# A change to a kernel

A Trainium2 kernel in raw Bass. Each change is traced through the code before it is run; then its result is given, and at the end why.

## The inputs

From the reference program:

~~~python
D_MODEL = 1024
BATCH = 1
SEQ = 1024
DEPTH = 1
DEC_BATCH = 8
DEC_SEQ = 4
PAST_LEN = 8192
PAGE_SIZE = 128
D_A = D_MODEL // 2
H_A = 4
DK = D_A // H_A
DV = D_A // H_A
D_B = D_MODEL - D_A
POOL_WINDOWS = (2, 4, 8, 16)
POOL_GROUP = D_B // len(POOL_WINDOWS)
POOL_HIST = max(POOL_WINDOWS) - 1
D_MIX = D_A + D_B
D_IN = 4 * D_A + D_B
CHUNK = 64
N_EXPERTS = 32
TOP_K = 4
D_FF = 1024
SWIGLU_LIMIT = 7.0
SWIGLU_ALPHA = 1.702
EPS = 1e-6
kernel_name = "hymba_hgrn2_pool_moe_adaln_step"
_drawn_inputs = setup_inputs
def setup_inputs(seed: int = 0) -> dict:
    key = jax.random.key(seed)
    ks = jax.random.split(key, 24)
    f32 = jnp.float32
    nrm = lambda k, shp, s: jax.random.normal(k, shp, f32) * s
    return {
        "x_prompt": nrm(ks[0], (BATCH, SEQ, D_MODEL), 1.0),
        "x_sample": nrm(ks[1], (DEC_BATCH, DEC_SEQ, D_MODEL), 1.0),
        "state_hgrn": nrm(ks[2], (DEPTH, DEC_BATCH, H_A, DK, DV), 0.5),
        "state_pool": nrm(ks[3], (DEPTH, DEC_BATCH, POOL_HIST, D_B), 1.0),
        "c_prompt": nrm(ks[4], (BATCH, D_MODEL), 1.0),
        "c_sample": nrm(ks[5], (DEC_BATCH, D_MODEL), 1.0),
        "w_ada": nrm(ks[6], (DEPTH, D_MODEL, 6 * D_MODEL), 0.5 * D_MODEL ** -0.5),
        "b_ada": nrm(ks[7], (DEPTH, 6 * D_MODEL), 0.02),
        "norm1": 1.0 + nrm(ks[8], (DEPTH, D_MODEL), 0.02),
        "norm2": 1.0 + nrm(ks[9], (DEPTH, D_MODEL), 0.02),
        "w_in": nrm(ks[10], (DEPTH, D_MODEL, D_IN), D_MODEL ** -0.5),
        "lower_bounds": nrm(ks[11], (DEPTH + 1, D_A), 0.5),
        "hgrn_norm": 1.0 + nrm(ks[12], (DEPTH, H_A, DV), 0.02),
        "w_pool": nrm(ks[13], (DEPTH, len(POOL_WINDOWS), POOL_GROUP, POOL_GROUP), POOL_GROUP ** -0.5),
        "pool_scale": 1.0 + nrm(ks[14], (DEPTH, D_B), 0.1),
        "w_out": nrm(ks[15], (DEPTH, D_MIX, D_MODEL), D_MIX ** -0.5),
        "w_router": nrm(ks[16], (DEPTH, D_MODEL, N_EXPERTS), D_MODEL ** -0.5),
        "b_router": nrm(ks[17], (DEPTH, N_EXPERTS), 0.01),
        "w_gu": nrm(ks[18], (DEPTH, N_EXPERTS, D_MODEL, 2 * D_FF), D_MODEL ** -0.5),
        "b_gu": nrm(ks[19], (DEPTH, N_EXPERTS, 2 * D_FF), 0.02),
        "w_down": nrm(ks[20], (DEPTH, N_EXPERTS, D_FF, D_MODEL), D_FF ** -0.5),
        "b_down": nrm(ks[21], (DEPTH, N_EXPERTS, D_MODEL), 0.02),
        "final_norm": 1.0 + nrm(ks[22], (D_MODEL,), 0.02),
    }
def setup_inputs(seed=0):
    import zlib
    import numpy as np
    out = dict(_drawn_inputs(seed))
    spreads = {}
    factors = {'norm1': 3.156,
     'norm2': 3.0,
     'hgrn_norm': 5.531,
     'b_router': 20.056,
     'b_gu': 8.0,
     'b_down': 42.403,
     'final_norm': 7.897}
    for name, (base, spread) in spreads.items():
        noise = np.random.default_rng([zlib.crc32(name.encode()), seed]).standard_normal(out[name].shape)
        drawn = base * np.exp(spread * noise) if base else spread * noise
        out[name] = __import__('jax').numpy.asarray(drawn.astype(out[name].dtype))
    for name, factor in factors.items():
        out[name] = (out[name] * factor).astype(out[name].dtype)
    return out
~~~

## The kernel

This version passes the check below. Parts that the changes do not touch are left out, as marked.

~~~python
from contextlib import ExitStack
import concourse.bass as bass
from concourse import mybir
F32 = mybir.dt.float32
F32R = mybir.dt.float32r
BF16 = mybir.dt.bfloat16
I32 = mybir.dt.int32
U32 = mybir.dt.uint32
ALU = mybir.AluOpType
ACT = mybir.ActivationFunctionType
AX = mybir.AxisListType.X
P = 128
D = 1024
KT = D // P
H = 4
# ... lines 16 to 20 left out
NB, TS = 8, 4
NS = NB * TS
TILES = NTOK // P
NT = NTOK + NS
NC = 1 + NB
MODS = 6
SH1, SC1, G1, SH2, SC2, G2 = range(MODS)
E = 32
TOPK = 4
FF = 1024
# ... lines 31 to 34 left out
ITEM = P
TAILS = (32, 64)
TAIL = max(TAILS)
# ... lines 38 to 46 left out
CHUNKS = TILES // 2
USLOTS = 3
STEPS = 12
# ... lines 50 to 65 left out
def mixing(nc, a, scratch, out, keep):
    s = Signals(nc, "mix")
    with ExitStack() as ctx:
        def sb(name, shape, dt=F32):
            return ctx.enter_context(nc.sbuf_tensor(name, shape, dt))
        pdense, ident = keep["pdense"], keep["ident"]
        ada_w, fq = keep["ada_w"], keep["fq"]
        w_out, spare = keep["w_out"], keep["spare"]
# ... lines 74 to 79 left out
        small = sb("small", [P, P])
# ... lines 81 to 85 left out
        ones = sb("ones", [P, P])
# ... lines 87 to 91 left out
        iota_e = sb("iota_e", [P, E])
        iota_i = sb("iota_i", [P, E], I32)
        entries = sb("entries", [P, TILES + 1], I32)
        slot0 = sb("slot0", [P, E])
# ... lines 96 to 107 left out
        hot, hotp = hots[:, 0:TOPK * E], hots[:, TOPK * E:2 * TOPK * E]
# ... lines 109 to 114 left out
        ic = sb("ic", [P, 16])
        tab_f = sb("tab_f", [ITEMS + 2, 3], I32)
        region0 = sb("region0", [P, E])
        STARTS = -(-(NT - TAIL) // ITEM)
        starts = sb("starts", [P, STARTS])
        iota_pi = sb("iota_pi", [P, 1], I32)
        iota_p = sb("iota_p", [P, 1])
        ramp = sb("ramp", [P, RAMP], I32)
        ss_s, rs_s = sb("ss_s", [NS, 8]), sb("rs_s", [NS, 8])
        with ExitStack() as early:
            def at_first(name, shape, dt=F32):
                return early.enter_context(nc.sbuf_tensor(name, shape, dt))
# ... lines 127 to 129 left out
        with ExitStack() as ahead:
            def at_ahead(name, shape, dt=F32):
                return ahead.enter_context(nc.sbuf_tensor(name, shape, dt))
# ... lines 133 to 156 left out
        im = {n: f[:, j * E:(j + 1) * E] for j, n in enumerate(("m", "t", "cum", "le", "lem", "hot"))}
# ... lines 158 to 173 left out
        c9, sig = x1buf[0:NC, :], hTf[0:NC, :]
        T0, T1, L0, L1, X0, X1, X2, X3 = (ctx.enter_context(nc.psum_tensor(n, [P, 512], F32))
# ... lines 176 to 182 left out
        sample = {**quarters(1, 0, ("f", "q", "k", "lf")), **quarters(1, 1, ("b", "eb", "dk", "kend")),
# ... lines 184 to 193 left out
        S0 = w_i[:, :, :].rearrange("p b (h v) -> p b h v", h=H)
        Vz = w_g[0:NS, :, :]
        Qz = w_v[:, 0:2, :].rearrange("p a (c b t) -> p a c b t", c=2, b=NB)
        hist = w_v[0:NB * HIST, 2, :]
# ... lines 198 to 200 left out
        junk_s = h[0:NS, :].rearrange("p (k n) -> p k n", k=2)
        NV = H * NB * (HIST + TS)
# ... lines 203 to 209 stand in the diff
        u_ps = (L0, L1, X0, X1)
        def chunk_of(n):
# ... lines 212 to 222 left out
        def _(sp):
# ... lines 224 to 342 left out
            sp.dma_start(sample["f"], scratch["fqs"][0]).then_inc(s["fs_in"], 16)
            sp.dma_start(sample["q"], scratch["fqs"][1]).then_inc(s["fs_in"], 16)
            sp.wait_ge(s["g_mm"], t + 1)
            sp.dma_start(hT[:, 0:KT * NS], scratch["hTs"]).then_inc(s["hT_in"], 16)
            def rows_in_s(dst, m):
                for j in range(NB):
                    sp.dma_start(dst[j * TS:(j + 1) * TS, :, :], mod[1 + j:2 + j, m * D:(m + 1) * D].rearrange("o (k n) -> o k n", k=2).broadcast_to([TS, 2, HW])).then_inc(s["rows_s"], 16)
# ... lines 350 to 355 left out
            for j in range(NB):
                sp.dma_start(S0[:, j, :, :], a["state_hgrn"][0, j].rearrange("h k v -> k h v")).then_inc(s["s0_in"], 16)
            sp.dma_start(norm2_s, a["norm2"].rearrange("o (k n) -> o k n", k=2).broadcast_to([NS, 2, HW])).then_inc(s["rows_s"], 16)
# ... lines 359 to 362 left out
            sp.dma_start(out["H_s"][0, :, 0:HIST - TS, :], a["state_pool"][0, :, TS:HIST, :]).then_inc(s["st_out"], 16)
# ... lines 364 to 400 stand in the diff
        def _(pe):
# ... lines 402 to 425 left out
            def block_fq(n):
                c, panel, m = n // (2 * H), n // H % 2, n % H
                N, bank, tiles = width(c), u_ps[n % 4], 2 * c + 2 + (c == CHUNKS - 1)
# ... lines 429 to 449 left out
            def rows(bank, w, src, name):
# ... lines 451 to 453 left out
            def level(t, T, j):
# ... lines 455 to 467 left out
                for m in range(H):
                    left, right = (u["k"], u["q"]) if j == 0 else (xl, xl)
# ... lines 470 to 490 left out
            def project_sample(bank, w):
                for kt in range(KT):
                    for g in range(H):
                        last = pe.matmul(bank[g * NS:(g + 1) * NS, 0:P], hT[:, kt * NS:(kt + 1) * NS], w[:, kt, g * P:(g + 1) * P],
# ... lines 495 to 501 stand in the diff
                pe.wait_ge(s["lvl_s"], levels)
                pe.wait_ge(s["Qz"], 1)
                pe.wait_ge(s["s0_in"], 16 * NB)
                for j in range(NB):
                    for m in range(H):
                        pe.matmul(T1[m * NS:(m + 1) * NS, 0:P], Qz[:, m // 2, m % 2, j, :], S0[:, j, m, :], start=(j == 0), stop=False)
                for m in range(H):
                    last = pe.matmul(T1[m * NS:(m + 1) * NS, 0:P], sample["A"][0:NS, m * NS:(m + 1) * NS], sample["v"][0:NS, m * P:(m + 1) * P],
                                     start=False, stop=True)
                last.then_inc(s["o_mm"], 1)
            def states_sample(t, first, end):
                pe.wait_ge(s["kT"], t + 1)
# ... lines 514 to 521 stand in the diff
            def pooling(t, T):
                pe.wait_ge(s["w_small"], 48)
                pe.wait_ge(s["pool_d"], t + 1)
                for m in range(H):
                    last = pe.matmul(X2[:, m * T:(m + 1) * T], w_pool[:, m, :], of(T)["pw"][0][:, m * T:(m + 1) * T], start=True, stop=True)
# ... lines 527 to 532 left out
            def project_out(t, quarter):
                n, bank = quarter // 4, (X0, X1)[quarter // 4]
                if quarter == 0:
                    pe.wait_ge(s["oT"], t + 1)
                    pe.wait_ge(s["pool_y"], t + 1)
                    pe.wait_ge(s["w_out"], 16)
# ... lines 539 to 573 left out
            def tile(t, back):
# ... lines 575 to 593 left out
                if back == 2:
                    pe.wait_ge(s["x1"], t)
                    rank(t - 2, P, X1)
                pe.wait_ge(s["vx"], t + 2)
                rows(X3, w_g, hT, "g_mm")
# ... lines 599 to 602 left out
            pe.wait_ge(s["ident"], 1)
# ... lines 604 to 612 stand in the diff
                if p:
# ... lines 614 to 665 left out
            turn(X2, "v_mm")
            project_sample(T1, w_g)
            rank(t - 2, P, T0)
            level(t, P, 5)
            project_out(t - 1, 5)
            pe.wait_ge(s["hist_in"], 16)
# ... lines 672 to 678 stand in the diff
            level(u, NS, 0)
# ... lines 680 to 682 left out
            transpose_k(t, P, T0)
            mix(t, P, LV)
# ... lines 685 to 691 stand in the diff
            transpose_k(u, NS, X3)
            pe.wait_ge(s["x1"], t)
# ... lines 694 to 706 left out
            rank(t - 1, P, X3)
# ... lines 708 to 722 stand in the diff
            route_rows(u, NS)
# ... lines 724 to 733 stand in the diff
        def _(act):
# ... lines 735 to 738 left out
            def load_row(dst, m, name):
                act.dma_start(dst[:, :], mod[0:1, m * D:(m + 1) * D].broadcast_to([P, D])).then_inc(s[name], 16)
# ... lines 741 to 747 left out
            def norm_in_sample():
                act.wait_ge(s["rows_n"], 16 * (2 + NB))
# ... lines 750 to 753 left out
            def split_weights(panel):
                raw = (w_v, w_i)[panel]
# ... lines 756 to 774 left out
            def gate_fq(n):
                N = width(n // (2 * H))
# ... lines 777 to 799 left out
            def keep_v(t):
                act.wait_ge(s["v_mm"], t + 1)
                act.wait_ge(s["carried"], t + 1)
# ... lines 803 to 815 stand in the diff
                for m in range(H):
                    last = act.activation(sample["v"][0:NS, m * P:(m + 1) * P], X3[m * NS:(m + 1) * NS, 0:P], ACT.Copy)
# ... lines 818 to 823 left out
            def keep_i(t):
                act.wait_ge(s["i_mm"], t + 1)
                act.activation(v[:, :], X2[:, :], ACT.Copy).then_inc(s["v"], 1)
# ... lines 827 to 829 left out
            def k_rows(t, T, bank):
                act.wait_ge(s["kT_ps"], t + 1)
                act.activation(of(T)["kT"][0:T, :], bank[0:T, :], ACT.Copy).then_inc(s["kT"], 1)
# ... lines 833 to 952 left out
            soften(t - 1, P)
# ... lines 954 to 963 stand in the diff
            soften(t, P)
# ... lines 965 to 967 left out
            act.dma_start(keep["idx"][:, :], scratch["slots"][0:P, :]).then_inc(s["idx_in"], 16)
            for g in range(P // TAIL):
                act.dma_start(keep["idx_u"][g * TAIL:(g + 1) * TAIL, :], scratch["slots"][P:P + TAIL, :]).then_inc(s["idx_in"], 16)
            act.wait_ge(s["idx_in"], 16 * (1 + P // TAIL))
        @block.vector
        def _(dve):
# ... lines 974 to 1012 left out
            def split_weights(panel):
                raw = (w_v, w_i)[panel]
# ... lines 1015 to 1053 left out
            def border(t, T, i, B):
                n, u = H * T, of(T)
                left, right, border = halves(u["b"][:, 0:n], B)
# ... lines 1057 to 1121 left out
                dve.tensor_tensor(xr_s, xr_s, h2_s, ALU.add).then_inc(s["x1"], 1)
# ... lines 1123 to 1133 left out
            def add_state(j):
                dve.wait_ge(s["S_dec"], j + 1)
                dve.wait_ge(s["S_s_mm"], j + 1)
                rows = S0[:, j, :, :].rearrange("p h v -> p (h v)")
                dve.tensor_tensor(rows, rows, state_ps[j][:, :], ALU.add).then_inc(s["S_s"], 1)
# ... lines 1139 to 1160 left out
                dve.tensor_scalar(topf[0:T, :], topi[0:T, :], 0.0, None, ALU.add).then_inc(s["rt"], 1)
# ... lines 1162 to 1172 left out
                dve.tensor_scalar(sm[0:T, 8:12], sm[0:T, 1:5], sm[0:T, 6:7], None, ALU.mult).then_inc(s["rt"], 1)
# ... lines 1174 to 1179 left out
                dve.tensor_reduce(pos[0:T, :], hotp[0:T, :].rearrange("p (c e) -> p e c", c=TOPK), AX, ALU.add).then_inc(s["rt"], 1)
                dve.wait_ge(s["rt"], done + 8)
                dve.tensor_copy(pd, pos[0:T, :].unsqueeze(1)).then_inc(s["rt"], 1)
# ... lines 1183 to 1186 left out
                dve.tensor_tensor(pos[0:T, :], bank[0:T, 0:E], slot0[0:T, :], ALU.add).then_inc(s["rt"], 1)
# ... lines 1188 to 1192 left out
                dve.tensor_reduce(slotf[0:T, :], hot[0:T, :].rearrange("p (c e) -> p c e", c=TOPK), AX, ALU.add).then_inc(s["rt"], 1)
# ... lines 1194 to 1246 left out
            dve.memset(first_row[0:1, :], 1.0).then_inc(s["cT0"], 1)
# ... lines 1248 to 1257 stand in the diff
            dve.wait_ge(s["c_sig"], 2)
# ... lines 1259 to 1268 left out
            dve.wait_ge(s["cnt"], 1)
# ... lines 1270 to 1343 left out
            add_state(1)
            weigh(t, P)
            place(t, P, X3)
            add_state(2)
            logits(u, T)
            choose(u, T)
# ... lines 1350 to 1404 stand in the diff
                w = ap.rearrange("p (j two c) -> p j two c", two=2, c=B)
# ... lines 1406 to 1628 left out
            for j in range(NB):
                last_of = sample["eb"].rearrange("p (m b t) -> p b m t", m=H, b=NB)[:, j, :, TS - 1:TS]
                pool.tensor_tensor(S0[:, j, :, :], S0[:, j, :, :], last_of.broadcast_to([P, H, P]), ALU.mult).then_inc(s["S_dec"], 1)
# ... lines 1632 to 1641 left out
            pool.wait_ge(s["idx_in"], 16 * (1 + P // TAIL))
# ... lines 1643 to 1645 left out
            pool.indirect_dma_start(h[:, :], None, scratch["h2"][:, :], bass.IndirectOffsetOnAxis(ap=keep["idx"][:, 0:1], axis=0)).then_inc(keep["xg_in"], 16)
            pool.indirect_dma_start(mul2[0:TAIL, :], None, scratch["h2"][:, :],
                                    bass.IndirectOffsetOnAxis(ap=keep["idx_u"][0:TAIL, 0:1], axis=0)).then_inc(keep["xg_t_in"], 16)
    s.clear()
# ... lines 1650 to 1655 stand in the diff
    FREED = [max(ORDER.index((kt, 1)), *(q for q, kts in TAILED.items() if kt in kts)) + 1 for kt in range(KT)]
    DN = KT // 2
    with ExitStack() as ctx:
        def sb(name, shape, dt=F32):
            return ctx.enter_context(nc.sbuf_tensor(name, shape, dt))
        def ps(name):
            return ctx.enter_context(nc.psum_tensor(name, [P, 512], F32))
        raw = [w[:, 2 * c:2 * c + 2, :] for w in (keep["w_out"], keep["spare"]) for c in range(KT // 2)] + [sb(f"raw{c}", [P, 2, 1024]) for c in range(KT, KT + DN)]
        hi = [sb(f"hi{j}", [P, 2, 512], F32R) for j in range(RING)]
        lo = [sb(f"lo{j}", [P, 2, 512], F32R) for j in range(RING)]
        table = sb("table", [1, (ITEMS + 2) * 3], I32)
        identm = keep["ident"]
# ... lines 1668 to 1680 left out
        xs_t = sb("xs_t", [P, KT * TAIL])
        xg = keep["h"]
        xs = sb("xs", [P, KT, 2, P], F32R)
        sig, pair = sb("sigm", [P, 512]), sb("pair", [P, FF])
# ... lines 1685 to 1690 left out
        py = [ps("py0"), ps("py1")]
# ... lines 1692 to 1695 left out
        ALL = TILES + 1
        tiles = [(t, NS if t == TILES else P) for t in range(ALL)]
        pdense = keep["pdense"]
        late = [raw[c][:, half, :] for c in range(RING // 2, KT + DN) for half in range(2)]
        early = [raw[c][:, half, :] for c in range(RING // 2) for half in range(2)]
        x1 = late[0:ALL]
        gate2, fnorm, gate2_s, bdown = late[ALL], late[ALL + 1], late[ALL + 2], late[ALL + 3]
# ... lines 1703 to 1709 stand in the diff
        z = [py, pg[0], pg[1], pt]
# ... lines 1711 to 1758 left out
        @block.sync
# ... lines 1760 to 1766 stand in the diff
                    dst, src = raw[c][:, :, :].rearrange("p u n -> p (u n)"), gu_view[bass.ds(e, 1), c].rearrange("o p n -> (o p) n")
                else:
                    dst, src = raw[c][:, :, :], dn_view[bass.ds(e, 1), :, 2 * (c - KT):2 * (c - KT) + 2, :].rearrange("o p k n -> (o p) k n")
                sp.dma_start(dst, src).then_inc(s[f"raw{c}"], 16)
# ... lines 1771 to 1795 left out
            def rows_of(k):
                if k < ALL:
                    t, T = tiles[k]
                    sp.dma_start(x1[t][0:T, :], scratch["x1"][t * P:t * P + T, :]).then_inc(s[f"x1{t}"], 16)
                elif k == ALL:
                    sp.dma_start(gate2, scratch["mod"][0:1, G2 * D:].broadcast_to([P, D])).then_inc(s["rows"], 16)
                elif k == ALL + 1:
                    sp.dma_start(fnorm, a["final_norm"].unsqueeze(0).broadcast_to([P, D])).then_inc(s["rows"], 16)
                elif k == ALL + 2:
# ... lines 1805 to 1811 stand in the diff
                if t == FIRST:
                    sp.wait_ge(s["act_end"], 1)
                    sp.wait_ge(s["dve_end"], 1)
                sp.dma_start(acc[t][0:T, :], scratch["acc"][t * P:t * P + T, :]).then_inc(s[f"acc{t}"], 16)
            for t, T in tiles:
                sp.wait_ge(s["res"], t + 1)
                dst = out["y_s"].rearrange("b t d -> (b t) d") if t == TILES else out["y_p"][0, t * P:(t + 1) * P, :]
# ... lines 1819 to 1824 stand in the diff
                first = field(pool, item, 2, SLOTS - ITEM - TAIL)
                pool.dma_start(idx[:, :], scratch["slots"][bass.ds(first, P), :]).then_inc(s["idx"], 16)
                for T, rows in zip(TAILS, (idx_t, idx_u)):
                    for g in range(P // T):
                        pool.dma_start(rows[g * T:(g + 1) * T, :], scratch["slots"][bass.ds(first + P, T), :]).then_inc(s["idx"], 16)
# ... lines 1830 to 1834 left out
            def gather_tail():
                pool.indirect_dma_start(xg_t[:, :], None, scratch["h2"][:, :],
                                        bass.IndirectOffsetOnAxis(ap=idx_u[0:TAIL, 0:1], axis=0)).then_inc(s["xg_t"], 16)
# ... lines 1838 to 1879 left out
            def item(i, tail):
                with pool.If(field(pool, i + 1, 0, IDLE) < IDLE):
                    scatter(i, tail, "y_out", False)
# ... lines 1883 to 1888 stand in the diff
                if half == 0:
                    pe.wait_ge(s["xg"], item * 16 + 16)
                elif bank is pt[1]:
                    pe.wait_ge(s["xlo"], item * 2 + 1)
                for c in range(4):
                    last = pe.transpose(bank[:, c * P:(c + 1) * P], xg[:, (half * 4 + c) * P:(half * 4 + c + 1) * P], identm[:, :])
# ... lines 1895 to 2027 left out
            def run_in(count):
                for k in range(count):
                    pe.matmul(pg[k % 2][1][:, 0:P], identm[:, :], identm[:, :], start=True, stop=True)
# ... lines 2031 to 2034 left out
            pe.wait_ge(s["b_in"], 16)
# ... lines 2036 to 2042 stand in the diff
                pe.wait_ge(s[f"x1{t}"], 16)
                if t == 0:
# ... lines 2045 to 2050 stand in the diff
                    pe.wait_ge(s["sum"], t - 3)
                for c in range(2):
# ... lines 2053 to 2062 stand in the diff
                residual_rows(*tiles[t])
                bias_rows(*tiles[t - 1])
            bias_rows(*tiles[TILES - 1])
            pe.wait_ge(s["sum"], TILES - 3)
            bias_rows(*tiles[TILES])
        @block.scalar
        def _(act):
            def split_hi(i, q):
                act.wait_ge(s[f"raw{chunk(q % GRAINS)}"], (i + q // GRAINS) * 16 + 16)
                if q >= RING:
                    wait_used(act, i, q - RING)
                act.activation(hi[q % RING][:, :, :], grain(q % GRAINS), ACT.Copy).then_inc(s["hi"], 1)
            def rows_hi(item, half, bank=pt[1]):
                act.wait_ge(s["x_ps"], item * 2 + half + 1)
                act.activation(xs[:, half * 4:half * 4 + 4, 0, :], bank[:, :].rearrange("p (k t) -> p k t", k=4), ACT.Copy).then_inc(s["xhi"], 1)
            def squash(i, b):
                act.wait_ge(s["gate"], i * 2 + b + 1)
                act.activation(sig[:, :], gate[:, :], ACT.Sigmoid, scale=ALPHA).then_inc(s["sig"], 1)
# ... lines 2081 to 2083 left out
            def item(i, tail):
# ... lines 2085 to 2120 left out
                act.activation(y[:, 0:512], py[0][:, :], ACT.Copy).then_inc(s["y0"], 1)
                act.wait_ge(s["y_mm1"], i + 1)
                act.activation(y[:, 512:1024], py[1][:, :], ACT.Copy).then_inc(s["y1"], 1)
# ... lines 2124 to 2132 left out
            for q in range(5, RING):
                split_hi(0, q)
# ... lines 2135 to 2144 stand in the diff
                act.activation(sq[0:T, :], acc[t][0:T, :], ACT.Square, accum_out=ss[0:T, t:t + 1]).then_inc(s["ss"], 1)
                act.wait_ge(s["ss"], t + 1)
                act.activation(r[0:T, t:t + 1], ss[0:T, t:t + 1], ACT.Sqrt, scale=1.0 / D, bias=eps[0:T, :]).then_inc(s["root"], 1)
        @block.vector
        def _(dve):
            def split_lo(i, q):
                dve.wait_ge(s["hi"], i * GRAINS + q + 1)
                dve.tensor_tensor(lo[q % RING][:, :, :], grain(q % GRAINS), hi[q % RING][:, :, :].bitcast(F32), ALU.subtract).then_inc(s["lo"], 1)
            def rows_lo(item, half, bank=pt[1]):
                dve.wait_ge(s["xhi"], item * 2 + half + 1)
                dve.tensor_tensor(xs[:, half * 4:half * 4 + 4, 1, :], bank[:, :].rearrange("p (k t) -> p k t", k=4),
                                  xs[:, half * 4:half * 4 + 4, 0, :].bitcast(F32), ALU.subtract).then_inc(s["xlo"], 1)
# ... lines 2157 to 2240 left out
            dve.wait_ge(s["table"], 16)
            per_class(dve, item, head, foot)
# ... lines 2243 to 2255 stand in the diff
                    cut = slice(c * 512, (c + 1) * 512)
                    last = dve.tensor_tensor(acc[t][0:T, cut], acc[t][0:T, cut], z[t % 4][c][0:T, :], ALU.add)
                last.then_inc(s["sum"], 1)
            def gated_sample(t, T):
                dve.wait_ge(s[f"acc{t}"], 16)
                dve.wait_ge(s["bias"], t + 1)
                for c in range(2):
                    cut = slice(c * 512, (c + 1) * 512)
                    last = dve.tensor_tensor(acc[t][0:T, cut], acc[t][0:T, cut], z[t % 4][c][0:T, :], ALU.add)
# ... lines 2265 to 2273 stand in the diff
                dve.reciprocal(r[0:T, t:t + 1], r[0:T, t:t + 1]).then_inc(s["r"], 1)
# ... lines 2275 to 2277 left out
                dve.scalar_tensor_tensor(out=res[t % 3][0:T, :], in0=acc[t][0:T, :], scalar=r[0:T, t:t + 1], in1=fnorm[0:T, :],
# ... lines 2279 to 2289 left out
def build(nc, a, out):
# ... lines 2291 to 2305 left out
    with ExitStack() as ctx:
        keep = {
            "pdense": ctx.enter_context(nc.sbuf_tensor("pdense", [P, TILES + 1, E], F32)),
            "ident": ctx.enter_context(nc.sbuf_tensor("ident", [P, P], F32)),
            "h": ctx.enter_context(nc.sbuf_tensor("h", [P, D], F32)),
# ... lines 2311 to 2316 stand in the diff
        with nc.sbuf_tensor("ada_w", [P, 4, KT, HW], F32) as ada_w:
            keep["ada_w"] = ada_w
        with nc.sbuf_tensor("fq", [P, 2, 2, KT, HW], F32R) as fq:
            keep["fq"] = fq
        for name in ("w_out", "spare"):
            keep[name] = ctx.enter_context(nc.sbuf_tensor(name, [P, KT, D], F32))
# ... lines 2323 to 2341 left out
~~~

## The check

Each version is built for the chip and then run in the instruction-level simulator with its race detector on. The run must end, and the outputs must be finite and agree with the reference within bounds. A version can fail by a data race, a semaphore race, a deadlock, NaN or inf, wrong values, a read of memory that it has not written, or a refusal by the build. The simulator fills memory that was never written with NaN and refuses most reads of bytes that still belong to an earlier tile.

## Change 1, to the kernel above

~~~diff
--- before.py
+++ after.py
@@ -203,7 +203,7 @@
         vxs = mul1[:, 0:NV].rearrange("p (h b t) -> p h b t", h=H, b=NB)
         vtc = mul1[:, NV:NV + H * NS]
         lvl_ps, lvl_ps_s = (L0, L1), (X3, T1)
-        state_ps = (X1, X2, X0, X1, X2, X0, X1, X2)
+        state_ps = (X1, X2, X0, L0, X1, X2, X0, L0)
         row_p, row_s = lf, b[0:NS, :]
         ada_ps = (L0, L1, X0, X1) + (X2,) * (BEFORE - EARLY) + (T1,) * (len(PANELS) - BEFORE)
         BLOCKS_FQ = 2 * H * CHUNKS
@@ -364,37 +364,46 @@
             sp.dma_start(out["S_p"][0, 0].rearrange("h k v -> k h v"), S[:, :].rearrange("p (h v) -> p h v", h=H)).then_inc(s["st_out"], 16)
             store_x1(t)
             sp.wait_ge(s["out_mm"], 2 * TILES + 2)
-            def first_weights(w, c):
-                sp.dma_start(w[:, 2 * c:2 * c + 2, :].rearrange("p u n -> p (u n)"),
-                             a["w_gu"][0, 0, (c + (w is spare) * KT // 2) * P:(c + 1 + (w is spare) * KT // 2) * P, :]).then_inc(s["first_in"], 16)
-            first_weights(w_out, 0)
+            def first_weights(c):
+                w = (w_out, spare)[c // (KT // 2)]
+                k = c % (KT // 2)
+                sp.dma_start(w[:, 2 * k:2 * k + 2, :].rearrange("p u n -> p (u n)"), a["w_gu"][0, 0, c * P:(c + 1) * P, :]).then_inc(s["first_in"] if w is w_out else keep["raw_in"][k], 16)
+            def store_state(j):
+                sp.wait_ge(s["S_s"], j + 1)
+                sp.dma_start(out["S_s"][0, j].rearrange("h k v -> k h v"), S0[:, j, :, :]).then_inc(keep["st_out"], 16)
+            first_weights(0)
             store_h2(t)
             for c in range(1, KT // 2):
-                first_weights(w_out, c)
+                first_weights(c)
             sp.wait_ge(s["x1"], TILES + 1)
             sp.dma_start(scratch["x1"][NTOK:NT, :].rearrange("r (k n) -> r k n", k=2), xr_s).then_inc(s["x1_out"], 16)
-            sp.wait_ge(s["vrow"], 1)
+            sp.wait_ge(s["kept"], 3)
             sp.dma_start(out["H_p"][0, 0], row_p[P - HIST:P, :]).then_inc(s["st_out"], 16)
-            sp.wait_ge(s["vrow"], 2)
+            sp.wait_ge(s["kept"], 4)
             for j in range(NB):
                 sp.dma_start(out["H_s"][0, j, HIST - TS:HIST, :], row_s[j * TS:(j + 1) * TS, :]).then_inc(s["st_out"], 16)
             sp.wait_ge(s["h2"], 2 * TILES + 2)
             sp.dma_start(scratch["h2"][NTOK:NT, :].rearrange("r (k n) -> r k n", k=2), h2_s).then_inc(s["h2_out"], 16)
-            for j in range(NB):
-                sp.wait_ge(s["S_s"], j + 1)
-                sp.dma_start(out["S_s"][0, j].rearrange("h k v -> k h v"), S0[:, j, :, :]).then_inc(s["st_out"], 16)
+            store_state(0)
             sp.wait_ge(s["h2_out"], 16 * (TILES + 2))
             sp.wait_ge(s["x1_out"], 16 * (TILES + 1))
             sp.wait_ge(s["h2T_ps"], 2 * TILES + 2)
-            sp.wait_ge(s["etop"], TILES + 1)
-            for c in range(KT // 2):
-                first_weights(spare, c)
+            for c in range(KT // 2, 3 * KT // 4):
+                first_weights(c)
+            for j in range(1, 3):
+                store_state(j)
             sp.wait_ge(s["items"], 1)
             sp.dma_start(scratch["table"], tab_f[:, :]).then_inc(s["tab_out"], 16)
+            sp.wait_ge(s["S_s_mm"], NB)
+            sp.wait_ge(s["etop"], TILES + 1)
+            for c in range(3 * KT // 4, KT):
+                first_weights(c)
+            for j in range(3, NB):
+                store_state(j)
             sp.wait_ge(s["tab_out"], 16)
-            sp.wait_ge(s["st_out"], 16 * (3 + 2 * NB))
+            sp.wait_ge(s["st_out"], 16 * (3 + NB))
             sp.wait_ge(s["zero_out"], 16 * -(-ROWS // P))
-            sp.wait_ge(s["first_in"], 16 * KT)
+            sp.wait_ge(s["first_in"], 16 * (KT // 2))
         LV = len(BLOCKS) + 1
         PRE = 2
         @block.tensor
@@ -495,7 +504,7 @@
                                          start=(kt == 0), stop=(kt == KT - 1))
                 last.then_inc(s["sam_mm"], 1)
             def turn(bank, name):
-                pe.wait_ge(s["row_s"], 1)
+                pe.wait_ge(s["kept"], 1)
                 pe.transpose(bank[:, 0:P], sample["row0"], ident[:, :]).then_inc(s[name], 1)
             def mix_sample(t, levels):
                 pe.wait_ge(s["v"], t + 1)
@@ -514,8 +523,10 @@
                 pe.wait_ge(s["Vz"], 1)
                 for j in range(first, end):
                     bank = state_ps[j]
-                    if j >= 3:
-                        pe.wait_ge(s["S_s"], j - 2)
+                    if j == 3:
+                        pe.wait_ge(s["x1"], t + 1)
+                    elif j > 3:
+                        pe.wait_ge(s["S_s"], j - 3)
                     for m in range(H):
                         last = pe.matmul(bank[:, m * P:(m + 1) * P], sample["kT"][0:NS, m * P:(m + 1) * P], Vz[:, j, m * P:(m + 1) * P], start=True, stop=True)
                     last.then_inc(s["S_s_mm"], 1)
@@ -604,9 +615,9 @@
             pe.wait_ge(s["c_silu"], 1)
             for kt in range(KT):
                 last = pe.transpose(T1[:, kt * NC:(kt + 1) * NC], sig[:, kt * P:(kt + 1) * P], ident[0:NC, 0:NC])
-            last.then_inc(s["cT_ps"], 1)
+            last.then_inc(s["begun_ps"], 1)
             pe.wait_ge(s["small_in"], 48)
-            pe.transpose(T0[:, 0:3 * H], small[0:3 * H, :], ident[0:3 * H, 0:3 * H]).then_inc(s["cols_ps"], 1)
+            pe.transpose(T0[:, 0:3 * H], small[0:3 * H, :], ident[0:3 * H, 0:3 * H]).then_inc(s["begun_ps"], 1)
             pe.wait_ge(s["cT"], 1)
             for p in range(EARLY):
                 ada(p)
@@ -672,7 +683,7 @@
             pe.wait_ge(s["v"], u + 1)
             for m in range(H):
                 last = pe.transpose(X3[:, m * NB * HIST:(m + 1) * NB * HIST], hist[:, m * P:(m + 1) * P], ident[0:NB * HIST, 0:NB * HIST])
-            last.then_inc(s["hist_ps"], 1)
+            last.then_inc(s["turned"], 1)
             level(t, P, 6)
             project_out(t - 1, 6)
             pe.wait_ge(s["vx"], u + 1)
@@ -685,7 +696,7 @@
             pe.wait_ge(s["gs"], u + 1)
             level(u, NS, 1)
             level(u, NS, 2)
-            pe.wait_ge(s["vtc"], 1)
+            pe.wait_ge(s["kept"], 2)
             pooling(t, P)
             mix_sample(u, len(BLOCKS_S) + 1)
             transpose_o(t, P)
@@ -708,15 +719,15 @@
             project_out_sample(u)
             for m in range(H):
                 last = pe.transpose(X2[:, m * P:(m + 1) * P], vx[:, m, HIST:HIST + P], ident[:, :])
-            last.then_inc(s["vrow_ps"], 1)
+            last.then_inc(s["turned"], 1)
             pe.wait_ge(s["x1"], u)
             for m in range(H):
                 last = pe.transpose(X0[0:NS, m * P:(m + 1) * P], vtc[:, m * NS:(m + 1) * NS], ident[:, :])
-            last.then_inc(s["vrow_ps"], 1)
+            last.then_inc(s["turned"], 1)
             states_sample(u, 0, 1)
             pe.wait_ge(s["lg"], t)
             route_rows(t, P)
-            pe.wait_ge(s["vrow"], 2)
+            pe.wait_ge(s["kept"], 4)
             states_sample(u, 1, 3)
             route_logits(t, P)
             pe.wait_ge(s["lg"], u)
@@ -724,10 +735,10 @@
             pe.wait_ge(s["rank_used"], t)
             rank(t, P, X3)
             route_logits(u, NS)
-            states_sample(u, 3, 5)
+            states_sample(u, 3, 6)
             pe.wait_ge(s["rank_used"], u)
             rank(u, NS, X3)
-            states_sample(u, 5, NB)
+            states_sample(u, 6, NB)
         def o_ps(T, m):
             return L0[0:T, m * P:(m + 1) * P] if T == P else T1[m * T:(m + 1) * T, 0:P]
         @block.scalar
@@ -803,13 +814,13 @@
                 act.activation(vx[:, :, HIST:HIST + P], X3[:, :].rearrange("p (h t) -> p h t", h=H), ACT.Copy).then_inc(s["vx"], 1)
             def keep_row():
                 act.wait_ge(s["sam_mm"], 1)
-                act.activation(sample["row0"], X2[:, 0:P], ACT.Copy).then_inc(s["row_s"], 1)
+                act.activation(sample["row0"], X2[:, 0:P], ACT.Copy).then_inc(s["kept"], 1)
             def keep_v_sample(t):
                 act.wait_ge(s["v_mm"], t + 1)
                 act.activation(vxs[:, :, :, HIST:HIST + TS], X2[:, 0:H * NS].rearrange("p (h b t) -> p h b t", h=H, b=NB), ACT.Copy)
-                act.activation(vtc, X2[:, 0:H * NS], ACT.Copy).then_inc(s["vtc"], 1)
+                act.activation(vtc, X2[:, 0:H * NS], ACT.Copy).then_inc(s["kept"], 1)
             def keep_hist():
-                act.wait_ge(s["hist_ps"], 1)
+                act.wait_ge(s["turned"], 1)
                 act.activation(vxs[:, :, :, 0:HIST], X3[:, 0:H * NB * HIST].rearrange("p (h b t) -> p h b t", h=H, b=NB), ACT.Copy).then_inc(s["vx"], 1)
             def keep_i_sample():
                 act.wait_ge(s["sam_mm"], 2)
@@ -954,10 +965,10 @@
             load_table(ACT.Sqrt)
             o_cols(u, T)
             norm_out(t, P)
-            act.wait_ge(s["vrow_ps"], 1)
-            act.activation(row_p[:, :], X2[:, :], ACT.Copy).then_inc(s["vrow"], 1)
-            act.wait_ge(s["vrow_ps"], 2)
-            act.activation(row_s, X0[0:NS, :], ACT.Copy).then_inc(s["vrow"], 1)
+            act.wait_ge(s["turned"], 2)
+            act.activation(row_p[:, :], X2[:, :], ACT.Copy).then_inc(s["kept"], 1)
+            act.wait_ge(s["turned"], 3)
+            act.activation(row_s, X0[0:NS, :], ACT.Copy).then_inc(s["kept"], 1)
             h2_low(t, P)
             norm_out(u, T)
             load_table(ACT.Exp)
@@ -1248,10 +1259,10 @@
             dve.wait_ge(s["cT0"], 2)
             dve.wait_ge(s["c_sig"], 1)
             dve.tensor_tensor(sig, sig, c9, ALU.mult).then_inc(s["c_silu"], 1)
-            dve.wait_ge(s["cT_ps"], 1)
+            dve.wait_ge(s["begun_ps"], 1)
             dve.wait_ge(s["cT0"], 1)
             dve.tensor_copy(cT[:, :, 0:NC], T1[:, 0:KT * NC].rearrange("p (k c) -> p k c", k=KT)).then_inc(s["cT"], 1)
-            dve.wait_ge(s["cols_ps"], 1)
+            dve.wait_ge(s["begun_ps"], 2)
             dve.tensor_copy(cols[:, :], T0[:, 0:3 * H]).then_inc(s["cols"], 1)
             dve.wait_ge(s["cols"], 1)
             dve.tensor_tensor(lbd[:, :], cols[:, 0:H], cols[:, H:2 * H], ALU.subtract).then_inc(s["cols"], 1)
@@ -1350,55 +1361,56 @@
             weigh(u, T)
             weights_sample()
             place(u, T, X3)
-            for j in range(3, NB):
-                add_state(j)
             M = ITEMS + 2
+            listing = (TILES + 1) * STEPS
             dve.wait_ge(s["rank_used"], TILES + 1)
             cnt = pos
             dve.wait_ge(s["slotc"], TILES + 1)
-            dve.tensor_tensor(cnt[:, :], slot0[:, :], region0[:, :], ALU.subtract).then_inc(s["im0"], 1)
-            dve.wait_ge(s["im0"], 1)
+            dve.tensor_tensor(cnt[:, :], slot0[:, :], region0[:, :], ALU.subtract).then_inc(s["rt"], 1)
+            dve.wait_ge(s["rt"], listing + 1)
             over = f[:, 6 * E:6 * E + E * STARTS].rearrange("p (e c) -> p e c", c=STARTS)
-            dve.tensor_tensor(over, cnt[:, :].unsqueeze(2).broadcast_to([P, E, STARTS]), starts[:, :].unsqueeze(1).broadcast_to([P, E, STARTS]), ALU.is_gt).then_inc(s["im0"], 1)
-            dve.wait_ge(s["im0"], 2)
-            dve.tensor_reduce(im["m"], over, AX, ALU.add).then_inc(s["im0"], 1)
-            dve.wait_ge(s["im0"], 3)
+            dve.tensor_tensor(over, cnt[:, :].unsqueeze(2).broadcast_to([P, E, STARTS]), starts[:, :].unsqueeze(1).broadcast_to([P, E, STARTS]), ALU.is_gt).then_inc(s["rt"], 1)
+            dve.wait_ge(s["rt"], listing + 2)
+            dve.tensor_reduce(im["m"], over, AX, ALU.add).then_inc(s["rt"], 1)
+            dve.wait_ge(s["rt"], listing + 3)
             step = 3
-            dve.tensor_scalar(im["m"][:, 0:1], im["m"][:, 0:1], 1.0, None, ALU.max).then_inc(s["im0"], 1)
+            dve.tensor_scalar(im["m"][:, 0:1], im["m"][:, 0:1], 1.0, None, ALU.max).then_inc(s["rt"], 1)
             step += 1
-            dve.wait_ge(s["im0"], step)
-            dve.tensor_tensor_scan(im["cum"], ones[:, 0:E], im["m"], 0.0, ALU.mult, ALU.add).then_inc(s["im0"], 1)
-            dve.wait_ge(s["im0"], step + 1)
-            dve.tensor_scalar(im["le"][0:M, :], im["cum"][0:M, :], iota_p[0:M, 0:1], None, ALU.is_le).then_inc(s["im0"], 1)
-            dve.wait_ge(s["im0"], step + 2)
+            dve.wait_ge(s["rt"], listing + step)
+            dve.tensor_tensor_scan(im["cum"], ones[:, 0:E], im["m"], 0.0, ALU.mult, ALU.add).then_inc(s["rt"], 1)
+            dve.wait_ge(s["rt"], listing + step + 1)
+            dve.tensor_scalar(im["le"][0:M, :], im["cum"][0:M, :], iota_p[0:M, 0:1], None, ALU.is_le).then_inc(s["rt"], 1)
+            dve.wait_ge(s["rt"], listing + step + 2)
             dve.tensor_reduce(ic[0:M, 0:1], im["le"][0:M, :], AX, ALU.add)
-            dve.tensor_tensor(im["lem"][0:M, :], im["le"][0:M, :], im["m"][0:M, :], ALU.mult).then_inc(s["im0"], 1)
-            dve.wait_ge(s["im0"], step + 3)
+            dve.tensor_tensor(im["lem"][0:M, :], im["le"][0:M, :], im["m"][0:M, :], ALU.mult).then_inc(s["rt"], 1)
+            dve.wait_ge(s["rt"], listing + step + 3)
             dve.tensor_reduce(ic[0:M, 1:2], im["lem"][0:M, :], AX, ALU.add)
-            dve.tensor_scalar(im["hot"][0:M, :], iota_e[0:M, :], ic[0:M, 0:1], None, ALU.is_equal).then_inc(s["im0"], 1)
-            dve.wait_ge(s["im0"], step + 4)
+            dve.tensor_scalar(im["hot"][0:M, :], iota_e[0:M, :], ic[0:M, 0:1], None, ALU.is_equal).then_inc(s["rt"], 1)
+            dve.wait_ge(s["rt"], listing + step + 4)
             dve.tensor_tensor(ic[0:M, 2:3], iota_p[0:M, 0:1], ic[0:M, 1:2], ALU.subtract)
-            dve.tensor_tensor(im["hot"][0:M, :], im["hot"][0:M, :], cnt[0:M, :], ALU.mult).then_inc(s["im0"], 1)
-            dve.wait_ge(s["im0"], step + 5)
+            dve.tensor_tensor(im["hot"][0:M, :], im["hot"][0:M, :], cnt[0:M, :], ALU.mult).then_inc(s["rt"], 1)
+            dve.wait_ge(s["rt"], listing + step + 5)
             dve.tensor_reduce(ic[0:M, 3:4], im["hot"][0:M, :], AX, ALU.add)
-            dve.tensor_scalar(ic[0:M, 4:5], ic[0:M, 2:3], float(ITEM), None, ALU.mult).then_inc(s["im0"], 1)
-            dve.wait_ge(s["im0"], step + 6)
-            dve.tensor_tensor(ic[0:M, 5:6], ic[0:M, 3:4], ic[0:M, 4:5], ALU.subtract).then_inc(s["im0"], 1)
-            dve.wait_ge(s["im0"], step + 7)
+            dve.tensor_scalar(ic[0:M, 4:5], ic[0:M, 2:3], float(ITEM), None, ALU.mult).then_inc(s["rt"], 1)
+            dve.wait_ge(s["rt"], listing + step + 6)
+            dve.tensor_tensor(ic[0:M, 5:6], ic[0:M, 3:4], ic[0:M, 4:5], ALU.subtract).then_inc(s["rt"], 1)
+            dve.wait_ge(s["rt"], listing + step + 7)
             dve.scalar_tensor_tensor(out=ic[0:M, 6:7], in0=ic[0:M, 0:1], scalar=float(REGION), in1=ic[0:M, 4:5], op0=ALU.mult, op1=ALU.add)
             dve.tensor_scalar(ic[0:M, 7:8], ic[0:M, 0:1], float(E), float(IDLE), ALU.is_equal, ALU.mult)
             dve.tensor_scalar(ic[0:M, 8:9], ic[0:M, 5:6], float(ITEM), None, ALU.is_gt)
             dve.tensor_scalar(ic[0:M, 10:11], ic[0:M, 5:6], float(ITEM + TAILS[0]), None, ALU.is_gt)
-            dve.tensor_scalar(ic[0:M, 9:10], ic[0:M, 5:6], float(ITEM + TAIL), float(len(TAILS)), ALU.is_gt, ALU.mult).then_inc(s["im0"], 1)
-            dve.wait_ge(s["im0"], step + 8)
+            dve.tensor_scalar(ic[0:M, 9:10], ic[0:M, 5:6], float(ITEM + TAIL), float(len(TAILS)), ALU.is_gt, ALU.mult).then_inc(s["rt"], 1)
+            dve.wait_ge(s["rt"], listing + step + 8)
             dve.tensor_tensor(ic[0:M, 7:8], ic[0:M, 7:8], ic[0:M, 10:11], ALU.add)
-            dve.tensor_tensor(ic[0:M, 8:9], ic[0:M, 8:9], ic[0:M, 9:10], ALU.subtract).then_inc(s["im0"], 1)
-            dve.wait_ge(s["im0"], step + 9)
-            dve.tensor_tensor(ic[0:M, 7:8], ic[0:M, 7:8], ic[0:M, 8:9], ALU.add).then_inc(s["im0"], 1)
-            dve.wait_ge(s["im0"], step + 10)
+            dve.tensor_tensor(ic[0:M, 8:9], ic[0:M, 8:9], ic[0:M, 9:10], ALU.subtract).then_inc(s["rt"], 1)
+            dve.wait_ge(s["rt"], listing + step + 9)
+            dve.tensor_tensor(ic[0:M, 7:8], ic[0:M, 7:8], ic[0:M, 8:9], ALU.add).then_inc(s["rt"], 1)
+            dve.wait_ge(s["rt"], listing + step + 10)
             dve.tensor_scalar(tab_f[:, 0:1], ic[0:M, 7:8], 0.0, None, ALU.add)
             dve.tensor_scalar(tab_f[:, 1:2], ic[0:M, 0:1], float(E - 1), None, ALU.min)
             dve.tensor_scalar(tab_f[:, 2:3], ic[0:M, 6:7], float(SLOTS - ITEM - TAIL), None, ALU.min).then_inc(s["items"], 1)
+            for j in range(3, NB):
+                add_state(j)
         @block.gpsimd
         def _(pool):
             def halves(ap, B):
@@ -1650,6 +1662,9 @@
 def experts(nc, a, scratch, out, keep):
     s = Signals(nc, "moe")
     s["xg"], s["xg_t"] = keep["xg_in"], keep["xg_t_in"]
+    for c in range(KT // 2, KT):
+        s[f"raw{c}"] = keep["raw_in"][c - KT // 2]
+    s["st_out"] = keep["st_out"]
     GU, GRAINS, RING = 2 * KT, 3 * KT, 8
     ORDER = [(kt, b) for kt in range(4) for b in range(2)] + [(kt, b) for b in range(2) for kt in range(4, KT)]
     TAILED = {6: (0, 1, 2), 11: (3, 4, 5, 6, 7)}
@@ -1703,7 +1718,9 @@
         bdown_g = early[7]
         acc = late[ALL + 4:] + early
         FIRST = len(late) - ALL - 4
-        pT = [sig[0:E, :], xs_t[0:E, :], sb("pTs", [E, NS])]
+        STACK = 3 * E
+        pT = [hi[0][0:STACK, 0, :], hi[0][0:STACK, 1, :], sb("pTs", [E, NS])]
+        bd = hi[1]
         res = [xg[:, :], y[:, :], early[6]]
         sq = pair
         ppT = [pg[0][1], pg[1][1], pg[0][0]]
@@ -1760,7 +1777,7 @@
         def _(sp):
             sp.dma_start(table[:, :], scratch["table"].rearrange("i c -> (i c)").unsqueeze(0)).then_inc(s["table"], 16)
             sp.dma_start(bgu[0:PARTS * E, :], scratch["bias"]).then_inc(s["b_in"], 16)
-            for c in range(KT):
+            for c in range(KT // 2):
                 sp.sem_inc(s[f"raw{c}"], 16)
             def load(e, c):
                 if c < KT:
@@ -1805,7 +1822,8 @@
                     for j in range(NB):
                         sp.dma_start(gate2_s[j * TS:(j + 1) * TS, :], scratch["mod"][1 + j:2 + j, G2 * D:].broadcast_to([TS, D])).then_inc(s["rows_s"], 16)
                 elif k == ALL + 3:
-                    sp.dma_start(bdown[0:E, :], a["b_down"][0]).then_inc(s["bdown"], 16)
+                    for g in range(3):
+                        sp.dma_start(bdown[g * E:(g + 1) * E, :], a["b_down"][0]).then_inc(s["bdown"], 16)
             each_item(sp, item)
             sp.wait_ge(s["last"], 32)
             for t, T in tiles:
@@ -1819,6 +1837,7 @@
                 sp.dma_start(dst, res[t % 3][0:T, :]).then_inc(s[f"out{t % 3}"], 16)
             for j in range(3):
                 sp.wait_ge(s[f"out{j}"], 16 * (ALL // 3))
+            sp.wait_ge(s["st_out"], 16 * NB)
         @block.gpsimd
         def _(pool):
             def load_slots(item):
@@ -1883,6 +1902,10 @@
                 with pool.Else():
                     scatter(i, tail, "last", True)
             per_class(pool, item, head)
+            pool.wait_ge(s["rows"], 32)
+            for t, T in tiles[:TILES]:
+                pool.wait_ge(s[f"acc{t}"], 16)
+                pool.tensor_tensor(acc[t][0:T, :], acc[t][0:T, :], gate2[0:T, :], ALU.mult).then_inc(s["gated"], 1)
         @block.tensor
         def _(pe):
             def transpose_rows(item, half, bank=pt[1]):
@@ -2036,7 +2059,8 @@
             pe.wait_ge(s["table"], 16)
             per_class(pe, item, head, foot)
             for t, T in tiles:
-                last = pe.transpose(ppT[t // 4][0:E, t % 4 * P:t % 4 * P + T], pdense[0:T, t, :], identm[0:T, 0:T])
+                for g in range(1 if t == TILES else 3):
+                    last = pe.matmul(ppT[t // 4][g * E:(g + 1) * E, t % 4 * P:t % 4 * P + T], pdense[0:T, t, :], identm[0:T, 0:T], start=True, stop=True)
                 if t % 4 == 3 or t == TILES:
                     last.then_inc(s["pT_ps"], 1)
             def residual_rows(t, T):
@@ -2045,6 +2069,7 @@
                     pe.wait_ge(s["act_end"], 1)
                 if t == 1:
                     pe.wait_ge(s["pT"], 3)
+                    pe.wait_ge(s["pT_lo"], 2)
                 if t == 3:
                     pe.wait_ge(s["dve_end"], 1)
                 if t >= 4:
@@ -2053,10 +2078,16 @@
                     pe.matmul(z[t % 4][c][0:T, :], identm[0:T, 0:T], x1[t][0:T, c * 512:(c + 1) * 512], start=True, stop=False)
             def bias_rows(t, T):
                 if t == 0:
-                    pe.wait_ge(s["bdown_g"], 1)
-                rows = bdown if t == TILES else bdown_g
+                    pe.wait_ge(s["bd_hi"], 1)
+                    pe.wait_ge(s["bd_lo"], 1)
+                if t % 4 == 0 and t < TILES:
+                    pe.wait_ge(s["pT_lo"], t // 4 + 1)
                 for c in range(2):
-                    last = pe.matmul(z[t % 4][c][0:T, :], pT[t // 4][:, t % 4 * P:t % 4 * P + T], rows[0:E, c * 512:(c + 1) * 512], start=(t == TILES), stop=True)
+                    if t < TILES:
+                        left, right = pT[t // 4][:, t % 4 * P:(t % 4 + 1) * P], bd[0:STACK, c, :]
+                    else:
+                        left, right = pT[2][:, :], bdown[0:E, c * 512:(c + 1) * 512]
+                    last = pe.matmul(z[t % 4][c][0:T, :], left, right, start=(t == TILES), stop=True)
                 last.then_inc(s["bias"], 1)
             residual_rows(*tiles[0])
             for t in range(1, TILES):
@@ -2135,10 +2166,13 @@
             act.wait_ge(s["table"], 16)
             per_class(act, item)
             act.activation(spark[:, 1:2], spark[:, 0:1], ACT.Sqrt).then_inc(s["act_end"], 1)
+            act.wait_ge(s["dve_end"], 1)
             for j in range(3):
                 act.wait_ge(s["pT_ps"], j + 1)
-                n = 4 * P if j < 2 else NS
-                act.activation(pT[j][:, 0:n], ppT[j][0:E, 0:n], ACT.Copy).then_inc(s["pT"], 1)
+                n, rows = (4 * P, STACK) if j < 2 else (NS, E)
+                act.activation(pT[j][:, 0:n], ppT[j][0:rows, 0:n], ACT.Copy).then_inc(s["pT"], 1)
+            act.wait_ge(s["bdown_g"], 1)
+            act.activation(bd[0:STACK, :, :], bdown_g[0:STACK, :].rearrange("p (c n) -> p c n", c=2), ACT.Copy).then_inc(s["bd_hi"], 1)
             act.wait_ge(s["epsc"], 1)
             for t, T in tiles:
                 act.wait_ge(s["sum"], t + 1)
@@ -2243,13 +2277,18 @@
             dve.engine_nop().then_inc(s["dve_end"], 1)
             dve.memset(eps[:, :], EPS).then_inc(s["epsc"], 1)
             dve.wait_ge(s["rows"], 32)
-            dve.wait_ge(s["bdown"], 16)
+            dve.wait_ge(s["bdown"], 48)
             dve.wait_ge(s["act_end"], 1)
             dve.wait_ge(s["dve_end"], 1)
-            dve.tensor_tensor(bdown_g[0:E, :], bdown[0:E, :], gate2[0:E, :], ALU.mult).then_inc(s["bdown_g"], 1)
+            dve.tensor_tensor(bdown_g[0:STACK, :], bdown[0:STACK, :], gate2[0:STACK, :], ALU.mult).then_inc(s["bdown_g"], 1)
+            for j in range(2):
+                dve.wait_ge(s["pT"], j + 1)
+                third = pT[j][2 * E:STACK, :]
+                dve.tensor_tensor(third, ppT[j][2 * E:STACK, :], third.bitcast(F32), ALU.subtract).then_inc(s["pT_lo"], 1)
+            dve.wait_ge(s["bd_hi"], 1)
+            second = bd[E:2 * E, :, :]
+            dve.tensor_tensor(second, bdown_g[E:2 * E, :].rearrange("p (c n) -> p c n", c=2), second.bitcast(F32), ALU.subtract).then_inc(s["bd_lo"], 1)
             def gated(t, T):
-                dve.wait_ge(s[f"acc{t}"], 16)
-                dve.tensor_tensor(acc[t][0:T, :], acc[t][0:T, :], gate2[0:T, :], ALU.mult).then_inc(s["gated"], 1)
                 dve.wait_ge(s["bias"], t + 1)
                 dve.wait_ge(s["gated"], t + 1)
                 for c in range(2):
@@ -2265,9 +2304,9 @@
                 last.then_inc(s["biased"], 1)
                 dve.wait_ge(s["rows_s"], 16 * NB)
                 dve.wait_ge(s["biased"], 1)
-                dve.tensor_tensor(acc[t][0:T, :], acc[t][0:T, :], gate2_s[0:T, :], ALU.mult).then_inc(s["gated"], 1)
+                dve.tensor_tensor(acc[t][0:T, :], acc[t][0:T, :], gate2_s[0:T, :], ALU.mult).then_inc(s["gated_s"], 1)
                 dve.wait_ge(s[f"x1{t}"], 16)
-                dve.wait_ge(s["gated"], t + 1)
+                dve.wait_ge(s["gated_s"], 1)
                 dve.tensor_tensor(acc[t][0:T, :], acc[t][0:T, :], x1[t][0:T, :], ALU.add).then_inc(s["sum"], 1)
             def normed(t, T):
                 dve.wait_ge(s["root"], t + 1)
@@ -2311,6 +2350,8 @@
             "mul2": ctx.enter_context(nc.sbuf_tensor("mul2", [P, D], F32)),
             "xg_in": nc.alloc_semaphore("xg_in"),
             "xg_t_in": nc.alloc_semaphore("xg_t_in"),
+            "raw_in": [nc.alloc_semaphore(f"raw_in{c}") for c in range(KT // 2, KT)],
+            "st_out": nc.alloc_semaphore("st_out"),
             "idx": ctx.enter_context(nc.sbuf_tensor("idx", [P, 3], I32)),
             "idx_u": ctx.enter_context(nc.sbuf_tensor("idx_u", [P, 3], I32)),
         }
~~~

### Trace

1. Hunks in order.
 - `state_ps`: banks for j=3 and j=7 become L0.
 - SP tail: `first_weights(c)` signals `first_in` for w_out and `keep["raw_in"][k]` for spare. `store_state` signals `keep["st_out"]`. The spare loads split into chunks 4-5 and 6-7. The mixing-end waits shrink.
 - `row_s`, vtc, vrow, hist_ps, vrow_ps, cT_ps and cols_ps merge into `kept`, `turned` and `begun_ps`.
 - `states_sample`: new waits, and splits 3-6 and 6-8.
 - DVE listing: `im0` becomes `rt` with base `listing`; `add_state(3..7)` moves behind it.
 - experts: aliases raw4..7 and st_out; `pT` and `bd` sit in hi[0] and hi[1]; bdown is loaded three times.
 - The gate multiply moves to gpsimd. The bias matmuls become F32R on 96 rows. The final sample product uses `gated_s`.
 - build: five new kept semaphores.

2. State banks. j=4 reuses X1 from j=0 and waits S_s 1; j=5 reuses X2 and waits 2; j=6 reuses X0 and waits 3; j=7 reuses L0 and waits 4, which is `add_state(3)`. Each wait names the earlier reader of its bank. The first L0 use waits `x1 >= t+1`, the sample residual. Is another L0 reader still live there? The bank assignments of the router helpers are left out, so nothing is established against L0.

3. Can the moved additions deadlock? PE runs states 3,4,5, needing S_s of at most 2, then `rank(u, NS, X3)`, then 6 (S_s 3) and 7 (S_s 4). DVE does `add_state(1)` and `add_state(2)` before `choose(u)`, then `place(u, T, X3)`, then the listing, then `add_state(3)`, whose product PE made before rank u. That releases j=7. SP's `S_s_mm >= 8` follows and feeds nobody in this chain. No cycle appears.

4. Merged signals. `kept` is incremented only on ACT: row0 1, vtc 2, row_p 3, row_s 4. The v_mm that precedes vtc needs `kept >= 1`, so the order is fixed. SP waits 3 then 4, PE waits 1, 2, 4. `turned` is PE only: hist 1, then 2, 3. `begun_ps` is PE only: 1, 2. TensorE matmuls complete in program order, so each value has one meaning.

5. `listing = 9*12 = 108`. Step 1 waits 109. With step=4 the waits run 112, 113, up to step+10 = 122. Increments: three before the max, the max as fourth, then one per wait; the increment before `step + 10` is the fourteenth, 122. This matches provided each tile adds twelve; some of the helpers' increments are left out, but `STEPS = 12` and the `done + 8` waits fit a twelve-step tile.

6. Weight signals. w_out chunks give 4×16 to `first_in`, matching `16 * (KT // 2)`. Chunks 4..7 give raw4..7 their 16 each, and `sem_inc` now covers only c<4. The destination spare is in `keep`, so these loads may cross the phase boundary: ACT's `split_hi` waits `raw{chunk}` before reading. Chunks 4-5 no longer wait for etop or for `S_s` past 1; what spare holds in mixing is left out.

7. Mixing's `st_out`: H_s history 1, S_p 1, H_p 1, eight H_s rows, so 11 = `3 + NB`. The count is satisfied, but the eight S_s stores have moved to `keep["st_out"]`.

8. Gate multiply on gpsimd. `acc` has three late slots and six early ones. The loads from FIRST onward follow act_end and dve_end. Pool waits `rows >= 32` (gate2 and fnorm, 16 each) and acc{t}, and increments `gated`; DVE waits t+1. All operands are SBUF, as gpsimd requires. The sample tile uses its own `gated_s`.

9. Bias stack. `pdense` (T rows, 32 columns) against identity goes to partitions 0, 32, 64, each a legal column tile start. ACT writes 96 rows of hi[0] as F32R; DVE overwrites rows 64..95 with the remainder after pT. `bd` has rows 0..31 high, 32..63 low, 64..95 high. The sum is hi·hi + hi·lo + lo·hi, so the values hold. F32R operands are paired on both sides; the sample pair is F32 on both.

10. hi[0] and hi[1] ownership: ACT waits dve_end for DVE's readers, and pT_ps follows PE's earlier matmuls. PSUM: residual tile 1 overwrites pg[0] after `pT >= 3` and `pT_lo >= 2`, so DVE's reads of ppT are over. `bias_rows(0)` waits bd_hi and bd_lo. DVE does not wait on PE's later rows before pT_lo, so this chain is acyclic.

11. Now the lifetime of S0. `S0 = w_i[...]`, and `store_state(j)` issues a DMA whose source is `S0[:, j, :, :]`. Previously SP waited all of them through `16 * (3 + 2 * NB)` before mixing ended. Who waits `keep["st_out"]` now? The only wait is `sp.wait_ge(s["st_out"], 16 * NB)` after the last output store of experts. No earlier one can exist in unprinted unchanged lines, since the name is new.

12. Does experts write those bytes? The declaration of `w_i` is left out. It is raw for `split_weights`, whose output is fq; fq aliases w_out and spare by the nested `with` in build, and spare is refilled while S0 is still being added to, so S0 is not in spare. No printed keep entry offers another 16 KiB. A tensor of mixing's own context is released at its end, and experts allocates raw8..11 (32 KiB), eight hi (32 KiB) and eight lo (32 KiB), plus xs and others, over the released space.

13. Could an order come from elsewhere? SP's remaining waits, tab_out, first_in and zero_out, concern other transfers. The Trainium skill's DMA page says two DMAs through the same engine are not ordered, and only the full completion semaphore shows one has finished. So a later SP load into raw8, or ACT's first hi splits, has no printed wait after the stores of j=3..7, issued at the end of mixing. In practice the index and gather round trips may outlast them, but that is timing, not order.

14. Ranking: the unordered S0 source against experts' new tensors is first, resting on w_i being a mixing tensor. The unseen contents of spare chunks 4-5 are second. The bias rewrite, the merged counters and the gate move trace clean. The forecast is a data race at the phase boundary, with real uncertainty over where w_i lies.

Verdict before the run: it fails with a data race (chance of passing: 45 in 100).

### Result

The version passed the check.

## Why change 1 passed

A near version deadlocked:

~~~text
DeadlockException: Deadlock detected!
simulate(): machine quiescent with 5 timeline(s) still parked — deadlock:
  The program has branches, so an instruction said to be still to come may never run.
  Core 0: SP is stuck at I-7977 (UnconditionalBranch, just after kernel.py:1837): st_out (Sem106) is 128 and must be >= 304. Everything found on this core that adds to it has run; SP I-338 (DMACopy, kernel.py:373) is the last in program order.
  Core 0: PL is stuck at I-7991 (EventSemaphore, just after kernel.py:1908): barrier_Pool_Activation_PE_DVE_SP_gather (Sem96) is 3 and must be >= 4. SP I-7988 (Drain) would add 1, but comes 1 instruction after I-7977, where SP is stuck.
[cut]
~~~

From that version to this one:

~~~diff
--- before.py
+++ after.py
@@ -1838,5 +1838,5 @@
             for j in range(3):
                 sp.wait_ge(s[f"out{j}"], 16 * (ALL // 3))
-            sp.wait_ge(s["st_out"], 16 * (3 + 2 * NB))
+            sp.wait_ge(s["st_out"], 16 * NB)
         @block.gpsimd
         def _(pool):
~~~

The place that the near version broke is the split of one counter into two. `store_state` now signals `keep["st_out"]`, while mixing's own `s["st_out"]` keeps the H_s history, the S_p store, the H_p store and eight H_s rows: 3 + 8 = 11 transfers, matching `sp.wait_ge(s["st_out"], 16 * (3 + NB))`, which is 176.

In experts, `s["st_out"] = keep["st_out"]` names the other semaphore. Only the eight `store_state` calls, j = 0, 1–2 and 3–7, add to it, 16 each, so it ends at 128. The line `sp.wait_ge(s["st_out"], 16 * NB)` asks for exactly 128.

The near version kept the old total there, `16 * (3 + 2 * NB)`, which is 16 × 19 = 304. Its message says st_out "is 128 and must be >= 304" and that everything that adds to it has run. SP parks, and Pool's gather barrier stays at 3 of 4 because SP's drain comes after the parked wait.

The rule comes from the code and the message: a wait may ask no more than the increments to that one semaphore. The skill's DMA page adds that only the full count shows that the data landed, so 128 also covers all eight state stores.

On a chip. No chip run of this version is shown, and a pass in the simulator leaves that open.

The trace in hindsight. Step 13 went wrong, and step 14 and the verdict rest on it. Step 11 is true, for that wait is the only one on the new name, but it stopped short: it quoted `sp.wait_ge(s["st_out"], 16 * NB)` but used it only as evidence of lateness, without setting it against the eight stores. Step 7 had just counted both halves, so the tally of 8 × 16 = 128 was at hand.

Step 12 then took S0's bytes to be reused by experts. From `split_weights`, the refill of spare and the printed keep entries it argued that w_i is a mixing tensor, and from release at the context's end it concluded overlap with raw8 to raw11, hi or lo. Release permits reuse but does not prove it; no addresses were formed, so in the trace the overlap was a suspicion. The run reports no such race.

Step 5's count of fourteen increments, step 2's bank reuse and step 8's nine accumulators hold on recount.

To carry over. When a change moves some transfers to a new semaphore, recount every wait on both names against the increments left on each. Do not forecast a race from a released buffer until the overlap of bytes is shown and any order between the two accesses, their queue's included, has been checked.
